# A change to a kernel

A Trainium2 kernel in raw Bass. Each change is traced through the code before it is run; then its result is given, and at the end why.

## The inputs

From the reference program:

~~~python
D_MODEL = 1024
BATCH = 1
SEQ = 1024
DEPTH = 1
DEC_BATCH = 1
DEC_SEQ = 256
PAST_LEN = 128
N_ATT_HEADS = 4
ATT_HEAD_DIM = 64
ATT_V_DIM = 2 * ATT_HEAD_DIM
ROT_DIM = ATT_HEAD_DIM // 4
ROPE_THETA = 500000.0
Q_BLOCK = 128
ATT_QK_W = N_ATT_HEADS * 2 * ATT_HEAD_DIM
ATT_V_W = N_ATT_HEADS * ATT_V_DIM
HY_WIDTH = 512
FILTER_EMB = 33
FILTER_HIDDEN = 64
DECAY_TARGET = 1e-2
FAST_DECAY_PCT = 0.3
SLOW_DECAY_PCT = 1.5
N_BRANCH = 2
IN_W = 2 * ATT_QK_W + ATT_V_W + 3 * HY_WIDTH + N_BRANCH * D_MODEL
N_MEM = 256
X_HEADS = 4
X_HEAD_DIM = D_MODEL // X_HEADS
N_EXPERTS = 16
EC_CAPACITY_FACTOR = 2
EXPERT_FF = 1024
EPS = 1e-6
kernel_name = "hybrid_diffattn_hyena_ec_encoder"
F32 = jnp.float32
~~~

The reference program's inputs, by name, type and shape:

~~~text
x_prompt: float32 [1, 1024, 1024]
x_sample: float32 [1, 256, 1024]
mem_prompt: float32 [1, 256, 1024]
mem_sample: float32 [1, 256, 1024]
norm_mix: float32 [1, 1024]
w_in: float32 [1, 1024, 5120]
lambda_q1: float32 [1, 64]
lambda_k1: float32 [1, 64]
lambda_q2: float32 [1, 64]
lambda_k2: float32 [1, 64]
subln: float32 [1, 128]
w_br_attn: float32 [1, 512, 1024]
hy_conv_w: float32 [1, 3, 1536]
hy_conv_b: float32 [1, 1536]
filt_w1: float32 [1, 33, 64]
filt_b1: float32 [1, 64]
filt_w2: float32 [1, 64, 64]
filt_b2: float32 [1, 64]
filt_w3: float32 [1, 64, 1024]
filt_freq: float32 [1, 64]
filt_bias: float32 [1, 512]
w_br_hyena: float32 [1, 512, 1024]
w_out: float32 [1, 1024, 1024]
norm_x: float32 [1, 1024]
norm_mem: float32 [1, 1024]
w_xq: float32 [1, 1024, 1024]
w_xkv: float32 [1, 1024, 2048]
w_xo: float32 [1, 1024, 1024]
norm_ffn: float32 [1, 1024]
w_router: float32 [1, 1024, 16]
w_exp_gate: float32 [1, 16, 1024, 1024]
w_exp_up: float32 [1, 16, 1024, 1024]
w_exp_down: float32 [1, 16, 1024, 1024]
norm_final: float32 [1024]
~~~

## The kernel

This version passes the check below. Parts that the changes do not touch are left out, as marked.

~~~python
from contextlib import ExitStack
import numpy as np
import concourse.bass as bass
from concourse import mybir
F32 = mybir.dt.float32
U32 = mybir.dt.uint32
BF16 = mybir.dt.bfloat16
ACT = mybir.ActivationFunctionType
ALU = mybir.AluOpType
AX = mybir.AxisListType
P = 128
D = 1024
KD = D // P
LP, LS = 1024, 256
T = LP + LS
NTP, NTS = LP // P, LS // P
NT = NTP + NTS
CHUNKS = [(0, 512), (512, 512), (1024, 256)]
HEADS, DH, DV = 4, 64, 128
ROT = DH // 4
HY = 512
HG = HY // P
EMB, FH = 33, 64
COL_K, COL_V, COL_HY = 512, 1024, 1536
# ... lines 25 to 27 left out
NE, FF = 16, 1024
CP, CS = 2 * LP // NE, 2 * LS // NE
CE = CP + CS
EPS = 1e-6
LAM_INIT = 0.2
PI_LOW = 3.1415925
INV_2PI = float(np.float32(1 / (2 * np.pi)))
TWO_PI_A = 6.28125
TWO_PI_B = float(2 * np.pi - 6.28125)
ROUND = 12582912.0
V_MIX, V_X, V_MEM, V_FFN = 0, 8, 16, 24
V_CW, V_CB, V_FB, V_SUB, V_FREQ, V_B1, V_B2 = 32, 68, 80, 84, 85, 86, 87
NV = 88
def shape_tables():
# ... lines 42 to 74 left out
    perm = np.zeros((P, P), f)
# ... lines 76 to 88 left out
class Count:
    def __init__(self, eng, sem):
        self.eng, self.sem, self.base, self.n = eng, sem, 0, 0
    def inc(self, ins):
        ins.then_inc(self.sem, 1)
        self.n += 1
    def value(self):
        return self.base + self.n
    def wait(self):
        self.eng.wait_ge(self.sem, self.base + self.n)
    def enter(self, i, per):
        self.start, self.per = self.base + self.n, per
        self.base, self.n = i * per + (self.start - per), 0
# ... lines 102 to 110 stand in the diff
s_mm  smax_ready exp_ready  w_ready w_tr wt_ready pv_mm o_ready
 sub_sum sub_root sub_ready sub_tr at_ready
mg_in_0 mg_in_1 mg_mm mg_sig  m_ready wo_in xr_in wo_mm x1_ready
mem_in_0 mem_in_1 wxv_in_0 wxv_in_1 vm_mm vm_ready xb_in_0 xb_in_1 xb_mm q_ready xk_ready
xs_mm  xmax_ready xexp_ready  xp_ready xp_tr pt_ready xo_mm ot_ready
wx_in_0 wx_in_1 xo2_mm x2_ready acc_out acc_out_s hn_out_0 hn_out_1 wr_in rt_mm  rt_low rt_exp aff_ready aff_tr
# ... lines 117 to 119 left out
def encoder_kernel(nc, a, out_p, out_s):
    def rows_of(p, s, t, n):
        return (p if t < n else s)[(t % n) * P:(t % n + 1) * P, :]
    x_rows = [rows_of(a["x_prompt"][0], a["x_sample"][0], t, NTP) for t in range(NT)]
    out_rows = [rows_of(out_p[0], out_s[0], t, NTP) for t in range(NT)]
    mem_rows = [rows_of(a["mem_prompt"][0], a["mem_sample"][0], t, 2) for t in range(4)]
    w_in = a["w_in"][0]
# ... lines 127 to 129 left out
    with ExitStack() as ctx:
        sem = {n: ctx.enter_context(nc.semaphore(n)) for n in SEMS}
        arena = ctx.enter_context(nc.sbuf_tensor("arena", [P, 204 * 256], F32))
        PS = ctx.enter_context(nc.psum_tensor("banks", [P, 8, 512], F32))
        def at(kb, *dims):
            n = int(np.prod(dims))
            v = arena[:, int(kb * 256):int(kb * 256) + n]
            if len(dims) == 2:
                v = v.rearrange("p (a b) -> p a b", a=dims[0])
            if len(dims) == 3:
                v = v.rearrange("p (a b c) -> p a b c", a=dims[0], b=dims[1])
            return v
        def small(name, shape, dt=F32):
            return ctx.enter_context(nc.sbuf_tensor(name, shape, dt))
        vec, ident, perm = small("vec", [P, NV]), small("ident_sb", [P, P]), small("perm_sb", [P, P])
        ones, eps = small("ones", [P, 2]), small("eps", [P, 1])
        stat = small("stat", [P, 3, 16])
        invn = small("invn", [P, 2, HG])
        att = small("att", [P, 2, 4, 4])
        lam = small("lam", [P, 4])
        sub = small("sub", [P, 3, NT * HEADS])
        rw = small("rw", [P, KD, NE])
        idx_p, idx_s, idx_q = small("idx_p", [P, NE], U32), small("idx_s", [CS, NE], U32), small("idx_q", [P, NE], U32)
        gates = small("gates", [P, 2, NE])
        now_p, now_s = small("now_p", [P, 1], U32), small("now_s", [CS, 1], U32)
# ... lines 155 to 178 stand in the diff
        WT = [at(144 + 4 * i, KD, P) for i in range(2)]
        WQ, WK = at(160, KD, P), at(164, KD, P)
        QKRAW, RT = [at(168, T), at(173, T)], at(178, T)
        QK = [[at(100 + 5 * i, T) for i in range(3)], [at(184 + 5 * i, T) for i in range(3)]]
        LAMV = at(152, 4, DH)
        SQ = at(120, NT, HY)
        MT = at(60, KD, T)
        MGW = [(at(152 + 12 * b, KD, P), at(156 + 12 * b, KD, P), at(160 + 12 * b, HG, P), at(162 + 12 * b, HG, P))
# ... lines 187 to 213 left out
        FIN = [at(4 * t, D) for t in range(NT)]
        def blocked(dram, c0, n):
            return dram[:, bass.ds(c0, n)].rearrange("(k p) c -> p k c", p=P)
        def bank4(b):
            return PS[:, b, :].rearrange("p (a c) -> p a c", a=4)
        def wide(v, n):
            return v.unsqueeze(2).to_broadcast([v.shape[0], v.shape[1], n])
# ... lines 221 to 226 stand in the diff
            return (4 * q if q < 5 else 20 + 20 * (q - 5)) + 4
        DFT_ALL = 20 + 5 * 20
        N_MEM, N_X, N_FFN = NT, NT + 4, 2 * NT + 4
        NORMED = N_FFN + NT
        tiles = [slice(t * P, (t + 1) * P) for t in range(NT)]
        def keys(i):
            return (0, LP) if i < NTP else (LP, LS)
# ... lines 234 to 253 left out
        def roped(h, j):
            done = [part for job in TURN_JOBS[:j] for part, _ in job]
            return 3 * h + done.count(0), 6 * h + 2 * done.count(1)
# ... lines 257 to 264 stand in the diff
                sp.dma_start(VROW[row:row + r, :], v[0].rearrange("(r c) -> r c", c=P)).then_inc(sem["vec_in"], 16)
# ... lines 266 to 293 stand in the diff
            for g in range(HG):
                if g == 2:
                    sp.dma_start(WV, blocked(w_in, COL_V, HY)).then_inc(sem["wv_in"], 16)
                    sp.dma_start(COS, a["rope_cos"]).then_inc(sem["rope_in"], 16)
                    sp.dma_start(SIN, a["rope_sin"]).then_inc(sem["rope_in"], 16)
                if g >= 2:
                    sp.wait_ge(sem["hy_mm"], 3 * (2 * HG + g - 1))
                sp.dma_start(HYW[3 + g % 2], blocked(w_in, COL_HY + P * g, P)).then_inc(sem[f"hy_in_{g % 2}"], 16)
            sp.wait_ge(sem["inv_mm"], 3 * HG)
            for h in range(HEADS):
                if h:
                    sp.wait_ge(sem["qk_mm"], 5 * h)
                sp.dma_start(WQ, blocked(w_in, h * P, P)).then_inc(sem["wq_in"], 16)
                sp.dma_start(WK, blocked(w_in, COL_K + h * P, P)).then_inc(sem["wk_in"], 16)
            def merge_load(B, b):
                ga, gb, wa, wh = MGW[b]
                s = sem[f"mg_in_{b}"]
                sp.dma_start(ga, blocked(w_in, B * P + COL_GA, P)).then_inc(s, 16)
                sp.dma_start(gb, blocked(w_in, B * P + COL_GB, P)).then_inc(s, 16)
                sp.dma_start(wa, blocked(a["w_br_attn"][0], B * P, P)).then_inc(s, 16)
                sp.dma_start(wh, blocked(a["w_br_hyena"][0], B * P, P)).then_inc(s, 16)
# ... lines 315 to 319 left out
            sp.dma_start(perm[:, :], a["reverse"]).then_inc(sem["rev_in"], 16)
            sp.wait_ge(sem["s_mm"], 2 * UNITS)
            sp.dma_start(WO[1], blocked(a["w_out"][0], 512, 512)).then_inc(sem["wo_in"], 16)
            sp.wait_ge(sem["sub_ready"], 1)
            sp.dma_start(WO[0], blocked(a["w_out"][0], 0, 512)).then_inc(sem["wo_in"], 16)
# ... lines 325 to 331 left out
            sp.dma_start(X[:, 0:NTP, :], a["x_prompt"][0].rearrange("(t p) d -> p t d", p=P)).then_inc(sem["xr_in"], 16)
            sp.dma_start(X[:, NTP:NT, :], a["x_sample"][0].rearrange("(t p) d -> p t d", p=P)).then_inc(sem["xr_in"], 16)
            for m in (2, 3):
                sp.wait_ge(sem["xn_ready"], N_MEM + m - 1)
                sp.dma_start(MS[m % 2], mem_rows[m]).then_inc(sem[f"mem_in_{m % 2}"], 16)
            def xq_load(B, b):
                sp.dma_start(XQW[b], blocked(a["w_xq"][0], B * P, P)).then_inc(sem[f"xb_in_{b}"], 16)
                sp.dma_start(XKW[b], blocked(a["w_xkv"][0], B * P, P)).then_inc(sem[f"xb_in_{b}"], 16)
# ... lines 340 to 342 left out
            sp.dma_start(WXV[0], blocked(a["w_xkv"][0], D, 512)).then_inc(sem["wxv_in_0"], 16)
# ... lines 344 to 348 left out
            sp.dma_start(WXV[1], blocked(a["w_xkv"][0], D + 512, 512)).then_inc(sem["wxv_in_1"], 16)
            sp.wait_ge(sem["vm_mm"], 8)
            sp.dma_start(WXO[0], blocked(a["w_xo"][0], 0, 512)).then_inc(sem["wx_in_0"], 16)
            sp.wait_ge(sem["xs_mm"], NT)
            sp.dma_start(WXO[1], blocked(a["w_xo"][0], 512, 512)).then_inc(sem["wx_in_1"], 16)
            def expert_halves(e, first, which):
# ... lines 355 to 357 left out
                for n in which:
                    s, dst, w, c0 = halves[n]
# ... lines 360 to 369 left out
                sp.wait_ge(sem["xn_ready"], N_FFN + t + 1)
# ... lines 371 to 393 left out
        def _(pool):
            taps = Count(pool, sem["h_pool"])
            for r in range(NT):
                pool.wait_ge(sem["h_dve"], taps_at(r)[1])
                taps.inc(pool.tensor_tensor(SF[:, r, :], TAP[:, r % 2, 0, :], TAP[:, r % 2, 1, :], ALU.add))
                taps.inc(pool.tensor_tensor(DF[:, r, :], TAP[:, r % 2, 0, :], TAP[:, r % 2, 1, :], ALU.subtract))
            pool.wait_ge(sem["dft_mm"], 40)
# ... lines 401 to 419 left out
            def scatter(e, first):
# ... lines 421 to 428 left out
                pool.indirect_dma_start(acc, bass.IndirectOffsetOnAxis(ap=out_p_idx[:, 0:1], axis=0), YP, None,
                                        compute_op=ALU.add).then_inc(sem["scatter_p"], 16)
                pool.indirect_dma_start(acc_quarters, bass.IndirectOffsetOnAxis(ap=out_q_idx[:, 0:1], axis=0), YS, None,
                                        compute_op=ALU.add).then_inc(sem["scatter_s"], 16)
# ... lines 433 to 445 left out
        def _(pe):
            def product(out, pairs):
                for n, (l, r) in enumerate(pairs):
                    last = pe.matmul(out, l, r, start=(n == 0), stop=(n == len(pairs) - 1))
                return last
# ... lines 451 to 477 stand in the diff
                if q >= 2:
                    wait("dft_dve", dft_read(q - 2))
                for kind in (0, 2, 1, 3):
                    src = (even, odd)[kind % 2][kind // 2]
                    if j < 4:
                        pairs = [(FWD[:, kind, m, tiles[j]], src[:, 4 * (kind % 2) + m, :]) for m in range(4)]
# ... lines 484 to 533 stand in the diff
            loads = [3, 3]
            for g in range(HG):
# ... lines 536 to 542 stand in the diff
                else:
                    wait("inv_used", g)
                for odd in range(2):
                    product(PS[:, 3 + odd, :], [(KS[:, j, 2 * odd + s, tiles[g]], INV[:, 2 * odd + s, j, :])
                                                for s in range(2) for j in range(4)]).then_inc(sem["inv_mm"], 1)
                for odd in range(2):
                    last = product(PS[:, 5, odd * P:(odd + 1) * P],
                                   [(KS[:, 4, 2 * odd + s, tiles[g]], INVS[:, 2 * odd + s, :]) for s in range(2)])
                last.then_inc(sem["inv_mm"], 1)
            def project_job(h, j):
                if j == 0:
                    wait("wq_in", 16 * (h + 1))
                    wait("wk_in", 16 * (h + 1))
                    if h == 0:
                        wait("raw_ready", 3 * HG)
                        wait("inv_used", HG)
# ... lines 559 to 564 left out
                for n, (part, chunk) in enumerate(RAW_JOBS[j]):
                    c0, cn = CHUNKS[chunk]
                    last = product(PS[:, job_bank(h, j), n * cn:(n + 1) * cn],
# ... lines 568 to 573 stand in the diff
                    wait("k_roped", roped(h, j)[1])
                for n, (part, chunk) in enumerate(TURN_JOBS[j]):
                    c0, cn = CHUNKS[chunk]
                    last = product(PS[:, job_bank(h, j), n * cn:(n + 1) * cn], [(perm[:, :], QKRAW[part][:, c0:c0 + cn])])
# ... lines 578 to 602 left out
            def values(u):
# ... lines 604 to 609 left out
                product(PS[:, 6, (u % 4) * P:(u % 4 + 1) * P],
                        [(WT[u % 2][:, m, :], V[:, k0 // P + m, tiles[h]]) for m in range(kn // P)]).then_inc(sem["pv_mm"], 1)
# ... lines 612 to 614 left out
            for t in range(NT):
                if t >= 2:
                    wait("v_ready", t - 1)
                product(PS[:, 6 + t % 2, :], [(UT[:, k, tiles[t]], WV[:, k, :]) for k in range(KD)]).then_inc(sem["v_mm"], 1)
# ... lines 619 to 795 left out
            wait("rev_in", 16)
            wait("sorted_ready", 1)
            product(PS[:, 2, 0:4 * NE], [(perm[:, :], SORTED.rearrange("p k h -> p (k h)"))]).then_inc(sem["reversed"], 1)
# ... lines 799 to 801 left out
            pe.transpose(PS[:, 4, 2 * NE:3 * NE], SLOT_V[:, CS:CS + P], ident[0:NE, 0:NE]).then_inc(sem["idx_tr"], 1)
# ... lines 803 to 828 left out
            def down(e, first, last_one):
# ... lines 830 to 832 left out
                for n in range(2):
                    wait(f"ed{n}", e * 16 + 16)
                    product(PS[:, 6 + n, :], [(HE[:, f, 0:CP], WD[n][:, f, :]) for f in range(FF // P)]).then_inc(sem["dn_mm"], 1)
# ... lines 836 to 851 left out
                down(e, False, False)
            gate_up(NE - 1, False)
# ... lines 854 to 875 stand in the diff
                if q:
                    steps.wait()
# ... lines 878 to 903 stand in the diff
            act.wait_ge(sem["pad_zero"], 11)
# ... lines 905 to 911 stand in the diff
                act.wait_ge(sem["qk_mm"], 5 * h + j + 1)
                if h and j == 0:
                    act.wait_ge(sem["q_roped"], 3 * h)
                    act.wait_ge(sem["k_roped"], 6 * h)
                for n, (part, chunk) in enumerate(RAW_JOBS[j]):
                    c0, cn = CHUNKS[chunk]
                    last = act.copy(QKRAW[part][:, c0:c0 + cn], PS[:, job_bank(h, j), n * cn:(n + 1) * cn])
# ... lines 919 to 928 left out
            def maps(u):
                before, groups = turned(u)
                for g in range(groups):
# ... lines 932 to 935 left out
                    act.copy(WT[u % 2][:, 4 * g:4 * g + m, :], bank4(4 + g)[:, 0:m, :]).then_inc(sem["wt_ready"], 1)
            for j in range(5):
                raw_out_job(0, j)
            for t in range(NT):
                act.wait_ge(sem["v_mm"], t + 1)
                act.copy(V[:, t, :], PS[:, 6 + t % 2, :]).then_inc(sem["v_ready"], 1)
# ... lines 942 to 949 left out
            act.activation(sub[:, 1, :], sub[:, 0, :], ACT.Sqrt, scale=1.0 / DV, bias=eps[:, 0:1]).then_inc(sem["sub_root"], 1)
            def gates_out(B, b, first):
                for n, (c0, cn) in enumerate(CHUNKS):
# ... lines 953 to 956 left out
                    for part in range(2):
                        act.activation(SG[:, s, part, 0:cn], PS[:, 4 * s + part, 0:cn], ACT.Sigmoid).then_inc(sem["mg_sig"], 1)
# ... lines 959 to 969 left out
            def queries_out(B, b):
                for n, (c0, cn) in enumerate(CHUNKS):
                    act.wait_ge(sem["xb_mm"], B * 4 + (n + 1))
                    act.copy(QX[:, bass.ds(B, 1), c0:c0 + cn].rearrange("p a n -> p (a n)"), PS[:, 4 * b + n, 0:cn]).then_inc(sem["q_ready"], 1)
# ... lines 974 to 987 left out
            for i in range(NT):
                if i + 1 < NT:
                    cross_exps(i + 1)
                for half in range(2):
                    act.wait_ge(sem["xp_tr"], 2 * i + half + 1)
                    if i >= 2:
                        act.wait_ge(sem["xo_mm"], 2 * (i - 1))
                    act.copy(PT[i % 2][:, 4 * half:4 * half + 4, :], bank4(4 + half)).then_inc(sem["pt_ready"], 1)
# ... lines 996 to 1012 left out
            fin = Count(act, sem["fin_act"])
            for t in range(NT):
# ... lines 1015 to 1018 left out
                fin.wait()
                fin.inc(act.activation(stat[:, 1, t:t + 1], stat[:, 0, t:t + 1], ACT.Sqrt, scale=1.0 / D, bias=eps[:, 0:1]))
# ... lines 1021 to 1095 stand in the diff
                dve.reciprocal(stat[:, 2, col], stat[:, 1, col]).then_inc(sem["root_rec"], 1)
                if q >= 2:
                    dve.wait_ge(sem["xn_tr"], 2 * (q - 1))
                if stored and q >= N_FFN + 2:
                    dve.wait_ge(sem[f"hn_out_{q % 2}"], 16 * ((q - N_FFN) // 2))
                dve.wait_ge(sem["root_rec"], q + 1)
                dve.tensor_scalar(XN[q % 2], src, stat[:, 2, col], None, ALU.mult).then_inc(sem["xn_ready"], 1)
            def rows_in(q, dst, t, gain):
                for half in range(2):
                    dve.wait_ge(sem["xn_tr"], 2 * q + half + 1)
                    g = vec[:, gain + 4 * half:gain + 4 * half + 4]
                    dve.tensor_tensor(dst[:, 4 * half:4 * half + 4, tiles[t]], bank4(6 + half), wide(g, P), ALU.mult).then_inc(sem["ut_ready"], 1)
            def norm_stage(q0, n, src, dst, gain, stored=False):
                scaled(q0, src(0), stored)
                for t in range(n):
# ... lines 1111 to 1118 stand in the diff
                col = [V_CW + 12 * k + channel_tile for k in range(3)]
                segs = ((1, 0, LP), (LP + 3, LP, LS))
                for off, o, n in segs:
                    conv.inc(dve.tensor_scalar(to[:, o:o + n], raw[:, off:off + n], vec[:, col[1]:col[1] + 1],
                                               vec[:, V_CB + channel_tile:V_CB + channel_tile + 1], ALU.mult, ALU.add))
                for k, shift in ((0, -1), (2, 1)):
                    for m, (off, o, n) in enumerate(segs):
                        conv.wait()
                        ins = dve.scalar_tensor_tensor(to[:, o:o + n], raw[:, off + shift:off + shift + n], vec[:, col[k]:col[k] + 1],
# ... lines 1128 to 1134 stand in the diff
                else:
# ... lines 1136 to 1143 stand in the diff
                for out, l, r, op in ((T0, A0, P0, ALU.mult), (T1, B0, Q0, ALU.mult), (T0, T0, T1, ALU.subtract),
                                      (T1, A0, Q0, ALU.mult), (A0, B0, P0, ALU.mult), (T1, T1, A0, ALU.add),
                                      (A0, A1, P1, ALU.mult), (B0, B1, Q1, ALU.mult), (A0, A0, B0, ALU.subtract),
                                      (B0, A1, Q1, ALU.mult), (A1, B1, P1, ALU.mult), (B0, B0, A1, ALU.add),
                                      (P0, T0, A0, ALU.add), (P1, T1, B0, ALU.subtract),
                                      (Q0, T0, A0, ALU.subtract), (Q1, T1, B0, ALU.add)):
                    spec.wait()
                    spec.inc(dve.tensor_tensor(out, l, r, op))
                spec.wait()
            for c0, c1 in ((0, 1), (LP + 1, LP + 3), (LP + LS + 3, LP + LS + 4)):
                dve.memset(RAW0[:, c0:c1], 0.0).then_inc(sem["pad_zero"], 1)
            dve.memset(stat[:, :, :], 0.0).then_inc(sem["pad_zero"], 1)
            hz = step
            for g in range(HG):
# ... lines 1158 to 1161 left out
                for odd in range(2):
                    for s, bank, c0, c1, o, n in ((0, 3 + odd, 0, 512, 0, LP), (1, 5, odd * P, (odd + 1) * P, LP, LS)):
                        dst = Z[:, g, o + odd:o + n:2]
                        ins = dve.scalar_tensor_tensor(dst, PS[:, bank, c0:c1], invn[:, s, g:g + 1], dst, ALU.mult, ALU.add)
                        if odd and s:
                            ins.then_inc(sem["inv_used"], 1)
# ... lines 1168 to 1177 left out
            dve.tensor_reduce(lam[:, 0:1], LAMV[:, 0, :], AX.X, ALU.add).then_inc(sem["lam_sum"], 1)
            dve.tensor_reduce(lam[:, 1:2], LAMV[:, 2, :], AX.X, ALU.add).then_inc(sem["lam_sum"], 1)
# ... lines 1180 to 1182 left out
            dve.tensor_scalar(lam[:, 0:1], lam[:, 0:1], -LAM_INIT, None, ALU.add).then_inc(sem["lam_ready"], 1)
            dve.wait_ge(sem["inv_mm"], 3 * HG)
# ... lines 1185 to 1190 left out
            def rotate(h, j):
                q, k0, k1 = QK[h % 2]
                dve.wait_ge(sem["pm_mm"], 5 * h + j + 1)
                for n, (part, chunk) in enumerate(TURN_JOBS[j]):
# ... lines 1195 to 1198 left out
                    c0, cn = CHUNKS[chunk]
                    cols, o = slice(c0, c0 + cn), c0 % LP
                    raw = QKRAW[part][:, cols]
# ... lines 1202 to 1257 left out
            for q in range(3 * HEADS):
                h, n = q // 3, q % 3
                c0, cn = CHUNKS[n]
# ... lines 1261 to 1460 left out
~~~

## The check

Each version is built for the chip and then run in the instruction-level simulator with its race detector on. The run must end, and the outputs must be finite and agree with the reference within bounds. A version can fail by a data race, a semaphore race, a deadlock, NaN or inf, wrong values, a read of memory that it has not written, or a refusal by the build. The simulator fills memory that was never written with NaN and refuses most reads of bytes that still belong to an earlier tile. The race detector takes semaphore waits and drains, with what follows from them, as order. Queue order serves between TensorE's matmuls and transposes, except in the row-tile case below; on another engine it does not order a compute instruction's write after an earlier compute instruction's read, whatever the distance. It also counts as data races, when nothing orders them, two engines on one PSUM bank and 32-partition quadrant, reads included; two matmuls from different row tiles of one tiling mode into one bank and quadrant; and two Pool instructions in which different Q7 cores both read or both write the same 16 partitions, the cores being counted from each operand's start partition. A wait on an engine's compute instruction covers its earlier compute instructions. Most reads of SBUF or PSUM bytes last written under another tensor's name are refused, padding included.

## Change 1, to the kernel above

~~~diff
--- before.py
+++ after.py
@@ -102,9 +102,9 @@
     def leave(self, passes):
         assert self.n == self.per, (self.n, self.per)
         self.base, self.n = 0, self.start + passes * self.per
-SEMS = """dve_step vec_zero vec_in vec_tr vec_ready const_in rev_in feat_in decay_in fwd_in inv_in
-mlp_mm  arg_ready sin_ready h_mm h_dve tap_abs sums_ready h_pool norm_mm invn_ready
-dft_mm dft_act dft_dve x_in_0 x_in_1 x_in_2 norm_act root_rec xn_ready xn_tr ut_ready
+SEMS = """dve_step vec_zero vec_in vec_tr vec_ready const_in perm_in rev_in feat_in decay_in fwd_in inv_in
+mlp_mm mlp_used arg_ready sin_ready h_mm h_dve tap_abs taps_sum sums_ready h_pool norm_mm invn_ready
+dft_mm dft_act dft_dve x_in_0 x_in_1 x_in_2 x_in_3 x_in_4 norm_act root_rec xn_ready xn_tr ut_ready
 hy_in_0 hy_in_1 hy_in_2 hy_mm raw_ready pad_zero  conv_done z_ready z_tr zt_ready
 inv_mm  inv_used hz_ready wv_in v_mm v_ready lam_in  lam_sum lam_exp lam_ready
 wq_in wk_in rope_in qk_mm raw_qk pm_mm  q_roped k_roped k_zero
@@ -155,24 +155,23 @@
         turn = small("turn", [P, 1])
         out_p_idx, out_q_idx = small("out_p_idx", [P, 1], U32), small("out_q_idx", [P, 1], U32)
         UT = at(0, KD, T)
-        SF, DF = at(0, NT, HY), at(20, NT, HY)
-        DEC = at(60, NT, HY)
-        KS = at(80, 5, 4, HY)
-        TAP = at(80, 2, 2, HY)
-        FWD, FWDS = at(120, 4, 4, 512), at(152, 4, P)
-        FEAT, W3F, H1, H2 = at(154, T), at(159, 2 * HY), at(163, T), at(168, T)
-        ARG, RND, W1F, W2F, VROW = at(173, T), at(178, T), at(183, P), at(183.5, P), at(184, P)
-        HACC, HAB = at(186, 2, HY), at(192, 4, HY).rearrange("p (r s) c -> p r s c", r=2)
-        XS = [at(182 + 4 * i, D) for i in range(3)]
+        XS = at(80, NT, D)
         XN = [at(194 + 4 * i, D) for i in range(2)]
         SQJ = at(202, D // 2).bitcast(BF16)
+        FEAT, H1, ARG, RND, H2 = at(60, T), at(65, T), at(70, T), at(75, T), at(140, T)
+        W3F, W1F, W2F, VROW = at(145, 2 * HY), at(149, P), at(149.5, P), at(150, P)
+        SF, DF = at(80, NT, HY), at(100, NT, HY)
+        DEC = at(120, NT, HY)
+        TAP, HAB, HACC = at(188, 2, 2, HY), at(196, 2, HY), at(200, 2, HY)
         Z = at(40, HG, T)
         ZT = at(60, NT, HY)
+        HYW = [at(154 + 4 * i, KD, P) for i in range(3)] + [at(60, KD, P), at(64, KD, P)]
         RAW, CX, CH = [at(166, LP + LS + 4), at(171.25, LP + LS + 4)], at(176.5, T), at(182, T)
         RAW0, CX0 = at(68, LP + LS + 4), at(73.25, T)
-        HYW = [at(154 + 4 * i, KD, P) for i in range(3)] + [at(60, KD, P), at(64, KD, P)]
-        TEF, TE, AB, TT = at(60, 2, HY), at(188, 2, HY), at(192, 4, HY), at(200, 2, HY)
-        INV, INVS = at(154, 4, 4, 512), at(186, 4, P)
+        FWD, FWDS = at(120, 4, 4, 512), at(152, 4, P)
+        KS = at(154, 5, 4, HY)
+        TEF, TE, AB, T0, T1 = at(194, 2, HY), at(80, 2, HY), at(194, 4, HY), at(84, HY), at(202, HY)
+        INV, INVS = at(86, 4, 4, 512), at(118, 4, P)
         V, AO, AT = at(80, NT, HY), at(60, NT, HY), at(100, HEADS, T)
         WV, COS, SIN = at(120, KD, HY), at(136, LP), at(140, LP)
         PP = [[at(120 + 8 * i + 4 * c, LP) for c in range(2)] for i in range(2)]
@@ -221,6 +220,12 @@
         def taps_at(r):
             before = 2 * r + (r > 0) + (r > NTP)
             return before + 2, before + 2 + (r in (0, NTP))
+        BESIDE = {(1, 0): [("layer", 0), ("layer", 1)], (1, 1): [("layer", 2)], (3, 0): [("turn", 0)],
+                  (3, 1): [("taps", 0)], (3, 2): [("taps", 1)],
+                  (4, 0): [("taps", 2)], (4, 1): [("taps", 3)], (4, 2): [("taps", 4)],
+                  (5, 0): [("taps", 5)], (5, 1): [("taps", 6)], (5, 2): [("turn", 1)],
+                  (6, 0): [("taps", 7)], (6, 1): [("taps", 8)], (6, 2): [("taps", 9)],
+                  (7, 1): [("norms", 0)], (7, 2): [("turn", 2)]}
         def taps_summed(r):
             return 2 * (r + 1) - 1 - (r >= NTP)
         def dft_read(q):
@@ -257,8 +262,14 @@
         block = ctx.enter_context(nc.Block())
         @block.sync
         def _(sp):
+            sp.dma_start(ident[:, :], a["ident"]).then_inc(sem["const_in"], 16)
+            def x_load(i):
+                x = a["x_prompt"] if 2 * i < NTP else a["x_sample"]
+                r = 2 * i * P - (0 if 2 * i < NTP else LP)
+                sp.dma_start(XS[:, 2 * i:2 * i + 2, :], x[0][r:r + 2 * P, :].rearrange("(t p) d -> p t d", p=P)
+                             ).then_inc(sem[f"x_in_{i}"], 16)
+            x_load(0)
             sp.wait_ge(sem["vec_zero"], 1)
-            n_vec = 0
             for row, v, r in ((V_MIX, a["norm_mix"], 8), (V_X, a["norm_x"], 8), (V_MEM, a["norm_mem"], 8),
                               (V_FFN, a["norm_ffn"], 8), (V_CB, a["hy_conv_b"], 12), (V_FB, a["filt_bias"], 4),
                               (V_SUB, a["subln"], 1)):
@@ -266,28 +277,29 @@
             sp.dma_start(VROW[V_CW:V_CW + 36, :], a["hy_conv_w"][0].rearrange("k (r c) -> (k r) c", c=P)).then_inc(sem["vec_in"], 16)
             for row, v in ((V_FREQ, a["filt_freq"]), (V_B1, a["filt_b1"]), (V_B2, a["filt_b2"])):
                 sp.dma_start(VROW[row:row + 1, 0:FH], v).then_inc(sem["vec_in"], 16)
-            sp.dma_start(ident[:, :], a["ident"]).then_inc(sem["const_in"], 16)
-            sp.dma_start(perm[:, :], a["perm"]).then_inc(sem["const_in"], 16)
+            for i in range(1, NT // 2):
+                x_load(i)
+            def hyena_load(b):
+                c0 = COL_HY + HY * (1 + b % 2) + P * (b // 2)
+                sp.dma_start(HYW[b % 3], blocked(w_in, c0, P)).then_inc(sem[f"hy_in_{b % 3}"], 16)
+            hyena_load(0)
             sp.dma_start(FEAT[0:EMB, :], a["feat"]).then_inc(sem["feat_in"], 16)
             sp.dma_start(W1F[0:EMB, 0:FH], a["filt_w1"][0]).then_inc(sem["feat_in"], 16)
             sp.dma_start(W2F[0:FH, 0:FH], a["filt_w2"][0]).then_inc(sem["feat_in"], 16)
             sp.dma_start(W3F[0:FH, :], a["filt_w3"][0]).then_inc(sem["feat_in"], 16)
+            hyena_load(1)
+            hyena_load(2)
             sp.dma_start(DEC, a["decay"]).then_inc(sem["decay_in"], 16)
+            sp.dma_start(perm[:, :], a["perm"]).then_inc(sem["perm_in"], 16)
+            sp.dma_start(rw[:, :, :], blocked(a["w_router"][0], 0, NE)).then_inc(sem["wr_in"], 16)
+            for b in range(3, 2 * HG):
+                sp.wait_ge(sem["hy_mm"], 3 * (b - 2))
+                hyena_load(b)
+            sp.wait_ge(sem["h_mm"], NT)
+            sp.wait_ge(sem["h_dve"], taps_at(NT - 1)[1])
             sp.dma_start(FWD, a["fwd_p"]).then_inc(sem["fwd_in"], 16)
             sp.dma_start(FWDS, a["fwd_s"].rearrange("p a b c -> p (a b) c")).then_inc(sem["fwd_in"], 16)
-            sp.dma_start(rw[:, :, :], blocked(a["w_router"][0], 0, NE)).then_inc(sem["wr_in"], 16)
-            sp.wait_ge(sem["norm_mm"], 1)
-            for t in range(NT):
-                if t >= 3:
-                    sp.wait_ge(sem["xn_ready"], t - 2)
-                sp.dma_start(XS[t % 3], x_rows[t]).then_inc(sem[f"x_in_{t % 3}"], 16)
-            sp.wait_ge(sem["h_mm"], NT)
-            for b in range(2 * HG):
-                if b >= 3:
-                    sp.wait_ge(sem["hy_mm"], 3 * (b - 2))
-                c0 = COL_HY + HY * (1 + b % 2) + P * (b // 2)
-                sp.dma_start(HYW[b % 3], blocked(w_in, c0, P)).then_inc(sem[f"hy_in_{b % 3}"], 16)
-            sp.wait_ge(sem["z_ready"], HG)
+            sp.wait_ge(sem["dft_mm"], 20)
             sp.dma_start(INV, a["inv_p"]).then_inc(sem["inv_in"], 16)
             sp.dma_start(INVS, a["inv_s"].rearrange("p a b c -> p (a b) c")).then_inc(sem["inv_in"], 16)
             sp.wait_ge(sem["dft_mm"], 40)
@@ -451,27 +463,39 @@
             def wait(name, v):
                 pe.wait_ge(sem[name], v)
             wait("vec_in", 16 * 11)
-            wait("const_in", 32)
+            wait("const_in", 16)
             pe.transpose(PS[:, 0, 0:NV], VROW[0:NV, :], ident[0:NV, 0:NV]).then_inc(sem["vec_tr"], 1)
-            wait("feat_in", 64)
-            wait("vec_ready", 1)
-            for layer, (w, h) in enumerate(((W1F, FEAT), (W2F, H1))):
-                if layer:
-                    wait("sin_ready", 1)
-                for n, (c0, cn) in enumerate(CHUNKS):
-                    product(PS[:, n, 0:cn], [(w, h[:, c0:c0 + cn])]).then_inc(sem["mlp_mm"], 1)
-            wait("sin_ready", 2)
-            for r in range(NT):
-                if r >= 4:
-                    wait("h_dve", taps_at(r - 4)[0])
-                b = 2 * (r % 4)
-                product(PS[:, b, :], [(H2[:, tiles[r]], W3F[:, 0:HY])])
-                product(PS[:, b + 1, :], [(H2[:, tiles[r]], W3F[:, HY:2 * HY])]).then_inc(sem["h_mm"], 1)
-            wait("sums_ready", 1)
-            for s in range(2):
-                for g in range(HG):
-                    last = product(PS[:, 0, 4 * s + g:4 * s + g + 1], [(HACC[:, s, tiles[g]], ones[:, 0:1])])
-            last.then_inc(sem["norm_mm"], 1)
+            def turn_rows(q):
+                wait("xn_ready", q + 1)
+                for half in range(2):
+                    if q >= 1:
+                        wait("ut_ready", 2 * (q - 1) + half + 1)
+                    for k in range(4):
+                        last = pe.transpose(PS[:, 6 + half, k * P:(k + 1) * P], XN[q % 2][:, tiles[4 * half + k]], ident[:, :])
+                    last.then_inc(sem["xn_tr"], 1)
+            for t in range(NT):
+                turn_rows(t)
+            def filter_layer(layer, n):
+                c0, cn = CHUNKS[n]
+                w, h = ((W1F, FEAT), (W2F, H1))[layer]
+                if n == 2:
+                    wait("mlp_used", 3 * layer + 1)
+                product(PS[:, 6 + n % 2, 0:cn], [(w, h[:, c0:c0 + cn])]).then_inc(sem["mlp_mm"], 1)
+            def filter_taps(r):
+                if r == 0:
+                    wait("sin_ready", 2)
+                if r in (0, 7):
+                    wait("zt_ready", 3 if r == 0 else 6)
+                else:
+                    wait("h_dve", taps_at(r - 1)[0])
+                product(PS[:, 6, :], [(H2[:, tiles[r]], W3F[:, 0:HY])])
+                product(PS[:, 7, :], [(H2[:, tiles[r]], W3F[:, HY:2 * HY])]).then_inc(sem["h_mm"], 1)
+            def filter_norms():
+                wait("sums_ready", 1)
+                for s in range(2):
+                    for g in range(HG):
+                        last = product(PS[:, 6, 4 * s + g:4 * s + g + 1], [(HACC[:, s, tiles[g]], ones[:, 0:1])])
+                last.then_inc(sem["norm_mm"], 1)
             def dft(q, even, odd):
                 j = q % 5
                 b = 4 * (q % 2)
@@ -484,50 +508,53 @@
                     else:
                         pairs = [(FWDS[:, kind, :], src[:, NTP + kind % 2, :])]
                     product(PS[:, b + kind, :], pairs).then_inc(sem["dft_mm"], 1)
-            wait("h_pool", 2 * NT)
-            wait("fwd_in", 32)
-            wait("invn_ready", 1)
-            for q in range(5):
-                dft(q, (SF, DF), (SF, DF))
-            def turn_rows(q):
-                wait("xn_ready", q + 1)
-                for half in range(2):
-                    if q >= 1:
-                        wait("ut_ready", 2 * (q - 1) + half + 1)
-                    for k in range(4):
-                        last = pe.transpose(PS[:, 6 + half, k * P:(k + 1) * P], XN[q % 2][:, tiles[4 * half + k]], ident[:, :])
-                    last.then_inc(sem["xn_tr"], 1)
-            wait("dft_dve", dft_read(3))
-            for t in range(NT):
-                turn_rows(t)
-            def hyena_project(b, slot, arrived, first_bank):
-                wait(f"hy_in_{arrived[0]}", arrived[1])
-                for n, (c0, cn) in enumerate(CHUNKS):
-                    product(PS[:, first_bank + n, 0:cn], [(HYW[slot][:, k, :], UT[:, k, c0:c0 + cn]) for k in range(KD)]
-                            ).then_inc(sem["hy_mm"], 1)
+            def hyena_chunk(b, n, slot, first_bank):
+                c0, cn = CHUNKS[n]
+                product(PS[:, first_bank + n, 0:cn], [(HYW[slot][:, k, :], UT[:, k, c0:c0 + cn]) for k in range(KD)]
+                        ).then_inc(sem["hy_mm"], 1)
             def turn_z(g):
                 wait("z_ready", g + 1)
                 for part, (n0, n1) in enumerate(((0, 4), (4, 8), (8, 10))):
                     if part == 2:
                         wait("zt_ready", 3 * g + 1)
-                    elif g >= 1:
-                        wait("zt_ready", 3 * g if part == 0 else 3 * g - 1)
                     for r in range(n0, n1):
                         base, odd = (256 * (r % 4), r // 4) if r < NTP else (LP, r - NTP)
                         last = pe.transpose(PS[:, 6 + part % 2, (r - n0) * P:(r - n0 + 1) * P],
                                             Z[:, g, base + odd:base + 256:2], ident[:, :])
                     last.then_inc(sem["z_tr"], 1)
-            wait("dft_dve", dft_read(4))
+            wait("feat_in", 64)
             wait("ut_ready", 2 * NT)
+            for n in range(3):
+                filter_layer(0, n)
             for b in range(2 * HG):
+                wait(f"hy_in_{b % 3}", 16 * (b // 3 + 1))
                 if b >= 2:
                     wait("raw_ready", b - 1)
-                hyena_project(b, b % 3, (b % 3, 16 * (b // 3 + 1)), 3 * (b % 2))
-                if b >= 2 and b % 2 == 0:
-                    turn_z(b // 2 - 1)
+                for n in range(3):
+                    hyena_chunk(b, n, b % 3, 3 * (b % 2))
+                    for kind, r in BESIDE.get((b, n), []):
+                        if kind == "layer":
+                            wait("sin_ready", 1)
+                            filter_layer(1, r)
+                        elif kind == "taps":
+                            filter_taps(r)
+                        elif kind == "norms":
+                            filter_norms()
+                        else:
+                            if r == 1:
+                                wait("h_dve", taps_at(6)[0])
+                            if r == 2:
+                                wait("invn_ready", 1)
+                            turn_z(r)
+            wait("h_pool", 2 * NT)
+            wait("fwd_in", 32)
+            wait("raw_ready", 2 * HG)
+            wait("zt_ready", 9)
+            for q in range(5):
+                dft(q, (SF, DF), (SF, DF))
+            wait("dft_dve", dft_read(3))
             turn_z(HG - 1)
             wait("zt_ready", 3 * HG)
-            wait("raw_ready", 2 * HG)
             for q in range(5, 10):
                 dft(q, (ZT, ZT), (ZT, ZT))
             wait("dft_dve", dft_read(8))
@@ -536,7 +563,9 @@
                 loads[g % 2] += 1
                 if g >= 1:
                     wait("raw_ready", 2 * HG + g)
-                hyena_project(2 * HG + g, 3 + g % 2, (g % 2, 16 * loads[g % 2]), 0)
+                wait(f"hy_in_{g % 2}", 16 * loads[g % 2])
+                for n in range(3):
+                    hyena_chunk(2 * HG + g, n, 3 + g % 2, 0)
                 if g == 0:
                     wait("dft_dve", DFT_ALL)
                     wait("inv_in", 32)
@@ -568,6 +597,8 @@
                                    [((WQ, WK)[part][:, k, :], UT[:, k, c0:c0 + cn]) for k in range(KD)])
                 last.then_inc(sem["qk_mm"], 1)
             def turn_job(h, j):
+                if h == 0 and j == 0:
+                    wait("perm_in", 16)
                 wait("raw_qk", 5 * (h + 1))
                 if h and j:
                     wait("q_roped", roped(h, j)[0])
@@ -854,22 +885,6 @@
             down(NE - 1, False, True)
         @block.scalar
         def _(act):
-            for layer, h in enumerate((H1, H2)):
-                act.wait_ge(sem["arg_ready"], layer + 1)
-                act.activation(h, ARG, ACT.Sin).then_inc(sem["sin_ready"], 1)
-            for r in range(NT):
-                act.wait_ge(sem["h_dve"], taps_at(r)[1])
-                if r >= 2:
-                    act.wait_ge(sem["dve_step"], 14 + taps_summed(r - 2))
-                act.activation(HAB[:, r % 2, :, :], TAP[:, r % 2, :, :], ACT.Abs).then_inc(sem["tap_abs"], 1)
-            def spectra(q):
-                for n, kind in enumerate((0, 2)):
-                    act.wait_ge(sem["dft_mm"], 4 * q + n + 1)
-                    if q >= 1:
-                        act.wait_ge(sem["dft_dve"], dft_read(q - 1))
-                    act.copy((TEF if q < 5 else TE)[:, n, :], PS[:, 4 * (q % 2) + kind, :]).then_inc(sem["dft_act"], 1)
-            for q in range(5):
-                spectra(q)
             steps = Count(act, sem["norm_act"])
             def normed(q, src):
                 col = q % 16
@@ -878,26 +893,50 @@
                 steps.inc(act.activation(SQJ, src, ACT.Square, accum_out=stat[:, 0, col:col + 1]))
                 steps.wait()
                 steps.inc(act.activation(stat[:, 1, col:col + 1], stat[:, 0, col:col + 1], ACT.Sqrt, scale=1.0 / D, bias=eps[:, 0:1]))
-            act.wait_ge(sem["pad_zero"], 7)
+            act.wait_ge(sem["vec_zero"], 1)
             for t in range(NT):
-                act.wait_ge(sem[f"x_in_{t % 3}"], 16 * (t // 3 + 1))
-                normed(t, XS[t % 3])
-            def raw_out(b, raw, first_bank):
-                for n, off in enumerate((1, 513, LP + 3)):
-                    cn = CHUNKS[n][1]
-                    act.wait_ge(sem["hy_mm"], 3 * b + n + 1)
-                    last = act.copy(raw[:, off:off + cn], PS[:, first_bank + n, 0:cn])
-                last.then_inc(sem["raw_ready"], 1)
+                act.wait_ge(sem[f"x_in_{t // 2}"], 16)
+                normed(t, XS[:, t, :])
+            def sines(layer):
+                act.wait_ge(sem["arg_ready"], layer + 1)
+                act.activation((H1, H2)[layer], ARG, ACT.Sin).then_inc(sem["sin_ready"], 1)
+            def magnitudes(r):
+                act.wait_ge(sem["h_dve"], taps_at(r)[1])
+                if r >= 1:
+                    act.wait_ge(sem["taps_sum"], taps_summed(r - 1))
+                act.activation(HAB, TAP[:, r % 2, :, :], ACT.Abs).then_inc(sem["tap_abs"], 1)
+            def spectra(q):
+                for n, kind in enumerate((0, 2)):
+                    act.wait_ge(sem["dft_mm"], 4 * q + n + 1)
+                    if q >= 1:
+                        act.wait_ge(sem["dft_dve"], dft_read(q - 1))
+                    act.copy((TEF if q < 5 else TE)[:, n, :], PS[:, 4 * (q % 2) + kind, :]).then_inc(sem["dft_act"], 1)
+            def raw_chunk(b, n, raw, first_bank):
+                off, cn = (1, 513, LP + 3)[n], CHUNKS[n][1]
+                act.wait_ge(sem["hy_mm"], 3 * b + n + 1)
+                ins = act.copy(raw[:, off:off + cn], PS[:, first_bank + n, 0:cn])
+                if n == 2:
+                    ins.then_inc(sem["raw_ready"], 1)
             def z_out(g):
                 for part, (n0, n1) in enumerate(((0, 4), (4, 8), (8, 10))):
                     act.wait_ge(sem["z_tr"], 3 * g + part + 1)
                     act.copy(ZT[:, n0:n1, tiles[g]], bank4(6 + part % 2)[:, 0:n1 - n0, :]).then_inc(sem["zt_ready"], 1)
+            sines(0)
+            act.wait_ge(sem["pad_zero"], 7)
             for b in range(2 * HG):
                 if b >= 2:
                     act.wait_ge(sem["conv_done"], b - 1)
-                raw_out(b, RAW[b % 2], 3 * (b % 2))
-                if b >= 2 and b % 2 == 0:
-                    z_out(b // 2 - 1)
+                for n in range(3):
+                    raw_chunk(b, n, RAW[b % 2], 3 * (b % 2))
+                    for kind, r in BESIDE.get((b, n), []):
+                        if kind == "taps":
+                            magnitudes(r)
+                        elif kind == "turn":
+                            z_out(r)
+                        elif (kind, r) == ("layer", 2):
+                            sines(1)
+            for q in range(5):
+                spectra(q)
             z_out(HG - 1)
             for q in range(5, 10):
                 spectra(q)
@@ -905,7 +944,8 @@
             for g in range(HG):
                 if g >= 1:
                     act.wait_ge(sem["conv_done"], 2 * HG + g)
-                raw_out(2 * HG + g, RAW0, 0)
+                for n in range(3):
+                    raw_chunk(2 * HG + g, n, RAW0, 0)
             act.wait_ge(sem["lam_sum"], 2)
             act.activation(lam[:, 2:4], lam[:, 0:2], ACT.Exp).then_inc(sem["lam_exp"], 1)
             def raw_out_job(h, j):
@@ -1021,75 +1061,18 @@
         @block.vector
         def _(dve):
             dve.memset(VROW, 0.0)
-            dve.memset(at(154, 30 * 256), 0.0)
-            dve.memset(ones[:, :], 1.0)
-            dve.memset(eps[:, :], EPS).then_inc(sem["vec_zero"], 1)
-            dve.wait_ge(sem["vec_tr"], 1)
-            dve.tensor_copy(vec[:, :], PS[:, 0, 0:NV]).then_inc(sem["vec_ready"], 1)
-            dve.wait_ge(sem["vec_ready"], 1)
-            c = step = Count(dve, sem["dve_step"])
-            for layer, vb in enumerate((V_B1, V_B2)):
-                if layer:
-                    dve.wait_ge(sem["sin_ready"], 1)
-                for n, (c0, cn) in enumerate(CHUNKS):
-                    dve.wait_ge(sem["mlp_mm"], 3 * layer + n + 1)
-                    c.inc(dve.tensor_scalar(ARG[:, c0:c0 + cn], PS[:, n, 0:cn], vec[:, vb:vb + 1], vec[:, V_FREQ:V_FREQ + 1],
-                                            ALU.add, ALU.mult))
-                c.wait()
-                c.inc(dve.tensor_scalar(RND, ARG, INV_2PI, ROUND, ALU.mult, ALU.add))
-                c.wait()
-                c.inc(dve.tensor_scalar(RND, RND, ROUND, None, ALU.subtract))
-                for part in (TWO_PI_A, TWO_PI_B):
-                    c.wait()
-                    c.inc(dve.scalar_tensor_tensor(ARG, RND, -part, ARG, ALU.mult, ALU.add))
-                c.wait()
-                dve.tensor_scalar(ARG, ARG, PI_LOW, -PI_LOW, ALU.min, ALU.max).then_inc(sem["arg_ready"], 1)
-            c = Count(dve, sem["h_dve"])
-            dve.wait_ge(sem["decay_in"], 16)
-            for r in range(NT):
-                dve.wait_ge(sem["h_mm"], r + 1)
-                if r >= 2:
-                    dve.wait_ge(sem["h_pool"], 2 * (r - 1))
-                c.wait() if r else None
-                for side in range(2):
-                    c.inc(dve.tensor_tensor(TAP[:, r % 2, side, :], PS[:, 2 * (r % 4) + side, :], DEC[:, r, :], ALU.mult))
-                assert c.value() == taps_at(r)[0]
-                c.wait()
-                if r in (0, NTP):
-                    c.inc(dve.memset(TAP[0:1, r % 2, 1, :], 0.0))
-                    c.wait()
-                assert c.value() == taps_at(r)[1]
-                into = HACC[:, r // NTP, :]
-                dve.wait_ge(sem["tap_abs"], r + 1)
-                if r in (0, NTP):
-                    step.inc(dve.tensor_tensor(into, HAB[:, r % 2, 0, :], HAB[:, r % 2, 1, :], ALU.add))
-                else:
-                    for side in range(2):
-                        step.wait()
-                        step.inc(dve.tensor_tensor(into, HAB[:, r % 2, side, :], into, ALU.add))
-            step.wait()
-            dve.memset(lam[:, :], 0.0).then_inc(sem["sums_ready"], 1)
-            dve.wait_ge(sem["norm_mm"], 1)
-            dve.reciprocal(invn[:, :, :].rearrange("p a b -> p (a b)"), PS[:, 0, 0:2 * HG]).then_inc(sem["invn_ready"], 1)
+            dve.memset(eps[:, :], EPS)
+            dve.memset(FEAT, 0.0)
+            dve.memset(at(145, 5 * 256), 0.0)
+            dve.memset(ones[:, :], 1.0).then_inc(sem["vec_zero"], 1)
             for raw in RAW:
                 for c0, c1 in ((0, 1), (LP + 1, LP + 3), (LP + LS + 3, LP + LS + 4)):
                     dve.memset(raw[:, c0:c1], 0.0).then_inc(sem["pad_zero"], 1)
             dve.memset(att[:, :, :, :], 0.0).then_inc(sem["pad_zero"], 1)
-            spec = Count(dve, sem["dft_dve"])
-            def butterflies(q, to):
-                b = 4 * (q % 2)
-                dve.wait_ge(sem["dft_act"], 2 * q + 2)
-                dve.wait_ge(sem["dft_mm"], 4 * q + 4)
-                te = TEF if q < 5 else TE
-                spec.inc(dve.tensor_tensor(to[0], te[:, 0, :], PS[:, b + 1, :], ALU.add))
-                spec.inc(dve.tensor_tensor(to[1], te[:, 0, :], PS[:, b + 1, :], ALU.subtract))
-                spec.inc(dve.tensor_tensor(to[2], PS[:, b + 3, :], te[:, 1, :], ALU.add))
-                spec.inc(dve.tensor_tensor(to[3], PS[:, b + 3, :], te[:, 1, :], ALU.subtract))
-                assert spec.value() == dft_read(q)
-            for q in range(5):
-                if q:
-                    spec.wait()
-                butterflies(q, [KS[:, q, m, :] for m in range(4)])
+            dve.wait_ge(sem["vec_tr"], 1)
+            dve.tensor_copy(vec[:, :], PS[:, 0, 0:NV]).then_inc(sem["vec_ready"], 1)
+            dve.wait_ge(sem["vec_ready"], 1)
+            step = Count(dve, sem["dve_step"])
             def scaled(q, src, stored):
                 dve.wait_ge(sem["norm_act"], 2 * q + 2)
                 col = slice(q % 16, q % 16 + 1)
@@ -1111,8 +1094,50 @@
                     if t + 1 < n:
                         scaled(q0 + t + 1, src(t + 1), stored)
                     rows_in(q0 + t, dst, t, gain)
-            dve.wait_ge(sem["dft_mm"], 20)
-            norm_stage(0, NT, lambda t: XS[t % 3], UT, V_MIX)
+            norm_stage(0, NT, lambda t: XS[:, t, :], UT, V_MIX)
+            def angles(layer):
+                c, vb = step, (V_B1, V_B2)[layer]
+                if layer:
+                    dve.wait_ge(sem["sin_ready"], 1)
+                for n, (c0, cn) in enumerate(CHUNKS):
+                    dve.wait_ge(sem["mlp_mm"], 3 * layer + n + 1)
+                    dve.tensor_scalar(ARG[:, c0:c0 + cn], PS[:, 6 + n % 2, 0:cn], vec[:, vb:vb + 1], vec[:, V_FREQ:V_FREQ + 1],
+                                      ALU.add, ALU.mult).then_inc(sem["mlp_used"], 1)
+                dve.wait_ge(sem["mlp_used"], 3 * layer + 3)
+                c.inc(dve.tensor_scalar(RND, ARG, INV_2PI, ROUND, ALU.mult, ALU.add))
+                c.wait()
+                c.inc(dve.tensor_scalar(RND, RND, ROUND, None, ALU.subtract))
+                for part in (TWO_PI_A, TWO_PI_B):
+                    c.wait()
+                    c.inc(dve.scalar_tensor_tensor(ARG, RND, -part, ARG, ALU.mult, ALU.add))
+                c.wait()
+                dve.tensor_scalar(ARG, ARG, PI_LOW, -PI_LOW, ALU.min, ALU.max).then_inc(sem["arg_ready"], 1)
+            taps, sums = Count(dve, sem["h_dve"]), Count(dve, sem["taps_sum"])
+            def decayed(r):
+                if r == 0:
+                    dve.wait_ge(sem["decay_in"], 16)
+                else:
+                    taps.wait()
+                dve.wait_ge(sem["h_mm"], r + 1)
+                if r >= 2:
+                    dve.wait_ge(sem["h_pool"], 2 * (r - 1))
+                for side in range(2):
+                    taps.inc(dve.tensor_tensor(TAP[:, r % 2, side, :], PS[:, 6 + side, :], DEC[:, r, :], ALU.mult))
+                assert taps.value() == taps_at(r)[0]
+                taps.wait()
+                if r in (0, NTP):
+                    taps.inc(dve.memset(TAP[0:1, r % 2, 1, :], 0.0))
+                    taps.wait()
+                assert taps.value() == taps_at(r)[1]
+                into = HACC[:, r // NTP, :]
+                dve.wait_ge(sem["tap_abs"], r + 1)
+                if r in (0, NTP):
+                    sums.inc(dve.tensor_tensor(into, HAB[:, 0, :], HAB[:, 1, :], ALU.add))
+                else:
+                    for side in range(2):
+                        sums.wait()
+                        sums.inc(dve.tensor_tensor(into, HAB[:, side, :], into, ALU.add))
+                assert sums.value() == taps_summed(r)
             conv, done = step, Count(dve, sem["conv_done"])
             def short_conv(b, raw, to, channel_tile):
                 dve.wait_ge(sem["raw_ready"], b + 1)
@@ -1128,7 +1153,7 @@
                                                        to[:, o:o + n], ALU.mult, ALU.add)
                         (done if k == 2 and m == 1 else conv).inc(ins)
                 done.wait()
-            for b in range(2 * HG):
+            def hyena_input(b):
                 g = b // 2
                 if b % 2 == 0:
                     short_conv(b, RAW[0], CX, HG + g)
@@ -1136,8 +1161,37 @@
                     short_conv(b, RAW[1], CH, 2 * HG + g)
                     dve.tensor_tensor(Z[:, g, :], CX, CH, ALU.mult).then_inc(sem["z_ready"], 1)
                     dve.wait_ge(sem["z_ready"], g + 1)
+            angles(0)
+            hyena_input(0)
+            angles(1)
+            hyena_input(1)
+            hyena_input(2)
+            for b, tiles_before in ((3, (0, 1)), (4, (2, 3, 4)), (5, (5, 6)), (6, (7, 8))):
+                for r in tiles_before:
+                    decayed(r)
+                hyena_input(b)
+            decayed(9)
+            sums.wait()
+            dve.memset(lam[:, :], 0.0).then_inc(sem["sums_ready"], 1)
+            dve.wait_ge(sem["norm_mm"], 1)
+            dve.reciprocal(invn[:, :, :].rearrange("p a b -> p (a b)"), PS[:, 6, 0:2 * HG]).then_inc(sem["invn_ready"], 1)
+            hyena_input(7)
+            spec = Count(dve, sem["dft_dve"])
+            def butterflies(q, to):
+                b = 4 * (q % 2)
+                dve.wait_ge(sem["dft_act"], 2 * q + 2)
+                dve.wait_ge(sem["dft_mm"], 4 * q + 4)
+                te = TEF if q < 5 else TE
+                spec.inc(dve.tensor_tensor(to[0], te[:, 0, :], PS[:, b + 1, :], ALU.add))
+                spec.inc(dve.tensor_tensor(to[1], te[:, 0, :], PS[:, b + 1, :], ALU.subtract))
+                spec.inc(dve.tensor_tensor(to[2], PS[:, b + 3, :], te[:, 1, :], ALU.add))
+                spec.inc(dve.tensor_tensor(to[3], PS[:, b + 3, :], te[:, 1, :], ALU.subtract))
+                assert spec.value() == dft_read(q)
+            for q in range(5):
+                if q:
+                    spec.wait()
+                butterflies(q, [KS[:, q, m, :] for m in range(4)])
             A0, A1, B0, B1 = (AB[:, m, :] for m in range(4))
-            T0, T1 = TT[:, 0, :], TT[:, 1, :]
             for q in range(5, 10):
                 butterflies(q, [A0, A1, B0, B1])
                 P0, P1, Q0, Q1 = (KS[:, q - 5, m, :] for m in range(4))
~~~

### Trace

1. Hunks in order.
   - SEMS gains `perm_in`, `mlp_used`, `taps_sum`, `x_in_3`, `x_in_4`.
   - The arena views move: `XS` to 80-120 KiB, filter scratch to 60-80 and 140-150.5, `SF`/`DF` to 80-120, `DEC` to 120-140, `TAP`/`HAB`/`HACC` to 188-204, `KS` to 154-194, `INV`/`INVS` to 86-120, and `TEF`, `TE`, `AB`, `T0`, `T1`.
   - `BESIDE` schedules filter work between hyena chunks.
   - SP issues loads in a new order with new waits.
   - PE runs norm, MLP, hyena with taps, then DFT, with filter work in banks 6-7.
   - `turn_job` gains a `perm_in` wait. ACT and DVE are reordered to match.

2. Sizes. `XS` is 10·4 KiB, `KS` 5·4·2 = 40 KiB, `INV` 32 KiB, `FWD` 32 KiB (120-152), `FWDS` 152-154, `TAP` 8 KiB (188-196), `HAB` 196-200, `HACC` 200-204, `AB` 194-202. `RAW[1]` ends just above 176.26, below `CX` at 176.5. Everything ends at or below 204.

3. Startup. `vec_in` counts 7+1+3 = 11 loads, and PE waits `16 * 11`. The last DVE memset increments `vec_zero`, covering `VROW`, `FEAT`, and 145-150 (`W3F`, `W1F`, `W2F`). SP waits for it before the vector and weight loads. Are `H1`/`H2` rows 64 and up ever unwritten? Weight padding and vector rows are zero, and `ARG` is written on all 128 partitions, so Sin writes them all. `eps` is covered by ACT's `vec_zero` wait, `ident` by `const_in`.

4. `x_load(4)`: `2*4 < 8` is false, so x_sample rows 0-256 go to tiles 8-9. ACT waits `x_in_{t // 2}` for 16, one load per semaphore. DVE reads `XS` after `norm_act`, which follows.

5. Early hyena loads. The first three go to 154-166 with no wait. No startup memset touches that range now; `RAW` pads begin at 166. Load 3 waits `hy_mm` 3, load 7 waits 15, which is the end of b=4 in slot 1. Slot counts are 3, 3, 2, agreeing with `loads = [3, 3]`.

6. MLP banks. Layer 0 starts after `ut_ready` 20, so banks 6-7 are free. Chunk 2 reuses bank 6 after `mlp_used` 1. Layer 1 starts after `sin_ready` 1, which follows DVE's reads; its chunk 2 waits 4. DVE's unchained chunk writes are disjoint, and `mlp_used` 3 or 6 precedes the read of `ARG`. `angles(1)` waits `sin_ready` 1 before overwriting `ARG`.

7. Can the first engines lock? ACT does `sines(0)`, then b=0 chunks; DVE does `hyena_input(0)`, then `angles(1)`. At (1,1) PE has issued all layer 1 chunks, so `arg_ready` reaches 2 and ACT goes on to chunk (1,2). That closes without a cycle.

8. `ZT` (60-80) overwrites `FEAT`, `H1`, `ARG`, `RND` at (3,0). Is ACT's earlier read of `ARG` in `sines(1)` ordered before its own write of `ZT`? Queue order alone would not count. Chunk (1,2) increments `raw_ready` to 2 after `sines(1)`; DVE waits for it, gives `z_ready` 1, PE gives `z_tr`, and ACT waits on that. This also covers `FEAT`, `H1` and `RND`.

9. Tap counts. `taps_at(0)` = (2,3), `taps_at(1)` = (5,5), `taps_at(8)` = (19,20), `taps_at(9)` = (22,22). DVE emits 3, fourteen for tiles 1-7 giving 17, then 20 and 22: equal. `taps_summed` gives 1, 3, ..., 15, 16, 18; the sums do the same. The asserts hold.

10. Banks 6-7 through the taps. Tap 0 waits `zt_ready` 3; taps 1-6 wait the previous tile's DVE reads. `turn_z(1)` waits `taps_at(6)[0]`; tap 7 waits `zt_ready` 6; taps 8-9 follow the rule; norms wait `sums_ready`; `turn_z(2)` waits `invn_ready`. The removed `elif g >= 1` wait in `turn_z` is therefore supplied by these and, for g=3, by `zt_ready` 9.

11. `HAB` now has one buffer: `magnitudes(r)` waits `taps_summed(r - 1)`. `TAP` has two slots: DVE at r+2 has passed `tap_abs` r+1 and waits `h_pool` 2(r+1). `TAP`, `HAB` and `HACC` overlap `XN` and `SQJ`; DVE's `xn_tr` 20 and `norm_act` waits come first, and `h_dve` carries them to ACT and Pool. Pool's `SF`/`DF` writes over `XS` inherit the same order.

12. Progress in the middle. At b=5 ACT needs `conv_done` 4, given by `hyena_input(3)` after tile 1; its `raw_ready` 4 comes before `magnitudes(1)`. At (5,2) PE needs tile 6, which DVE does before `hyena_input(5)`. At b=6 ACT needs 5; at b=7 it needs 6, and tile 9 follows `hyena_input(6)`, whose input (6,2) precedes `magnitudes(9)`. At (7,1) DVE reaches `sums_ready` before waiting for `raw_ready` 8. No cycle appears.

13. `FWD` over `DEC`, `H2`, `W3F`: SP waits `h_mm` 10 and `h_dve` 22, which cover PE's and DVE's last reads. PE's `feat_in` and DVE's `decay_in` waits cover the older loads.

14. First DFT. PE waits `h_pool` 20, `raw_ready` 8, `zt_ready` 9, so all eight banks are free for q=0 and q=1. `KS` covers `HYW`, `RAW`, `CX`, `CH` and part of `TAP`. PE and Pool reads are ordered through `dft_mm`; DVE's own reads by `done.wait()` and the `z_ready` 4 wait. `TEF` over `TAP`/`HAB` follows `dft_mm`, behind `h_pool` and `invn_ready`.

15. `turn_z(3)` follows `dft_read(3)` = 16, freeing banks 6-7. ACT runs `z_out(3)` after `spectra(4)`, and PE's q=4 products precede `turn_z(3)`, so both proceed. q=5 uses banks 4-7 after `zt_ready` 12.

16. `AB` overlaps `TEF`, and no `spec.wait()` stands before `butterflies(5)`. Is DVE's q=4 read ordered before A0's write? ACT's `spectra(5)` waits `dft_read(4)` = 20 and increments `dft_act`; DVE waits `dft_act` 12. Closed.

17. `INV` over `SF`/`DF`: SP waits `dft_mm` 20, after PE's last read; the dropped `z_ready` wait guarded the old address. `TE` and `T0` are written after later `dft_mm` values and do not meet `INV`. `T1` at 202 overlies `HACC`, read before `norm_mm`.

18. Later reuse. `V` (80-100) and `QKRAW` follow PE products issued after the inverse products. `WQ` loads wait `inv_mm` 12. `perm` is guarded by `perm_in` at its first use. Pool's lines after `dft_mm` 40 and the K zeroing are left out; nothing printed shows a conflict.

19. Engine rules. Pool touches no PSUM. Each new DVE operation has at most one PSUM tensor input, as the Trainium skill's PSUM page requires. All new tiles start at partition 0.

20. Weighing. No printed line gives a race, stall or unwritten read. The riskiest new access is `AB` over `TEF`, closed by `dve.wait_ge(sem["dft_act"], 2 * q + 2)` with ACT's `dft_read(q - 1)` wait. Next is `ZT` over `ARG`, closed by `raw_ready`. The remaining doubt sits in the unseen lines, mainly users of the moved addresses. The forecast is a pass.

Verdict before the run: it passes the check (chance of passing: 82 in 100).

### Result

The version passed the check.

## Why change 1 passed

A near version failed with a semaphore race:

~~~text
SemaphoreRace: SP (I-78) increments semaphore 105:const_in from 16 to 32 and is not ordered after PE (I-506)'s wait for it >= 16, which can be met by SP (I-52) (incremented it to 16) and also by this update: on hardware the wait may pass after either.
~~~

From that version to this one:

~~~diff
--- before.py
+++ after.py
@@ -103,5 +103,5 @@
         assert self.n == self.per, (self.n, self.per)
         self.base, self.n = 0, self.start + passes * self.per
-SEMS = """dve_step vec_zero vec_in vec_tr vec_ready const_in rev_in feat_in decay_in fwd_in inv_in
+SEMS = """dve_step vec_zero vec_in vec_tr vec_ready const_in perm_in rev_in feat_in decay_in fwd_in inv_in
 mlp_mm mlp_used arg_ready sin_ready h_mm h_dve tap_abs taps_sum sums_ready h_pool norm_mm invn_ready
 dft_mm dft_act dft_dve x_in_0 x_in_1 x_in_2 x_in_3 x_in_4 norm_act root_rec xn_ready xn_tr ut_ready
@@ -291,5 +291,5 @@
             hyena_load(2)
             sp.dma_start(DEC, a["decay"]).then_inc(sem["decay_in"], 16)
-            sp.dma_start(perm[:, :], a["perm"]).then_inc(sem["const_in"], 16)
+            sp.dma_start(perm[:, :], a["perm"]).then_inc(sem["perm_in"], 16)
             sp.dma_start(rw[:, :, :], blocked(a["w_router"][0], 0, NE)).then_inc(sem["wr_in"], 16)
             for b in range(3, 2 * HG):
@@ -598,4 +598,6 @@
                 last.then_inc(sem["qk_mm"], 1)
             def turn_job(h, j):
+                if h == 0 and j == 0:
+                    wait("perm_in", 16)
                 wait("raw_qk", 5 * (h + 1))
                 if h and j:
~~~

The easiest place to break was the split constant load. The passing kernel issued `ident` and `perm` together on `const_in`, and PE waited for 32, the full total, so no later increment could satisfy that wait early. Change 1 moves `perm` far down the SP queue and lowers the wait to `wait("const_in", 16)`, which is sound only if every other load that increments `const_in` is ordered after the wait or after the `ident` load that it counts. The line that ensures this is `sp.dma_start(perm[:, :], a["perm"]).then_inc(sem["perm_in"], 16)`.

The near version kept `const_in` on that load. The message names SP (I-78), taking the semaphore from 16 to 32, as unordered after PE (I-506)'s wait for 16. I-52 is the `ident` load and I-78 the `perm` load: only these two increment `const_in` in the printed code, and the printed SP lines put `perm` 26 instructions after `ident`, as the numbers do. The rule comes from the message: a wait must not be satisfiable by a different increment that is ordered neither after the wait nor after the increments it counts. The Trainium skill's DMA page gives the hardware reason: engines finish independently, so two loads in flight on one semaphore can fill a count before the first has landed. Harm on a chip was not run.

`perm` then gets its own wait. `wait("perm_in", 16)` in `turn_job`, at h = 0 and j = 0, stands before PE's first printed read of it. The near diff shows no such wait there; what that omission alone would do was not run.

The trace in hindsight. The forecast was right, but the case-deciding risk got only two clauses: step 3's "`ident` by `const_in`" and step 18's "`perm` is guarded by `perm_in` at its first use". Neither asked whether another increment could satisfy the lowered wait for 16; the single remaining `const_in` load is what answers it.

The recounted values agree: 11 vector loads, `hy_mm` 15 for load 7, `taps_at` totals 17, 20 and 22, `dft_read(3)` 16, `dft_act` 12.

Step 18 rested partly on left-out lines (K zeroing, Pool after `dft_mm` 40). The pass settles that doubt, and those about `AB` over `TEF` and `ZT` over `ARG`, for the simulator only.

To carry over. When two loads that shared a semaphore are moved apart and the first wait is lowered to one load's count, check that any other load that still increments that semaphore is ordered after that wait or after the load it counts, and that the moved load's first reader is ordered after that load, as its own wait does here.
